# A change to a kernel

A Trainium2 kernel in raw Bass. Each change is traced through the code before it is run; then its result is given, and at the end why.

## The inputs

From the reference program:

~~~python
D_MODEL = 1024
BATCH = 1
SEQ = 512
DEPTH = 2
RG_WIDTH = 1024
RG_BLOCKS = 16
RG_BLOCK_DIM = RG_WIDTH // RG_BLOCKS
CONV_WIDTH = 4
RG_C = 8.0
SB_HEADS = 8
SB_HEAD_DIM = 64
SB_WIDTH = SB_HEADS * SB_HEAD_DIM
FOX_HEADS = 8
FOX_HEAD_DIM = 64
FOX_WIDTH = FOX_HEADS * FOX_HEAD_DIM
N_BRANCHES = 3
D_FF = 2816
Q_BLOCK = 128
N_SUBLAYERS = 3
EPS = 1e-6
IN_SIZES = (RG_WIDTH, RG_WIDTH, 3 * SB_WIDTH, 3 * FOX_WIDTH, FOX_HEADS, N_BRANCHES * D_MODEL)
N_IN = sum(IN_SIZES)
kernel_name = "hybrid_rglru_stickbreak_fox_macaron_adaln"
_drawn_inputs = setup_inputs
def setup_inputs(seed: int = 0) -> dict:
    key = jax.random.key(seed)
    ks = jax.random.split(key, 32)
    f32 = jnp.float32
    L, D = DEPTH, D_MODEL
    def nrm(k, shape, fan_in, mult=1.0):
        return jax.random.normal(k, shape, f32) * (mult * fan_in ** -0.5)
    def gain(k, shape):
        return 1.0 + 0.01 * jax.random.normal(k, shape, f32)
    def small(k, shape):
        return 0.01 * jax.random.normal(k, shape, f32)
    a_c = jax.random.uniform(ks[12], (L, RG_WIDTH), f32, 0.9, 0.999)
    a = a_c ** (1.0 / RG_C)
    rg_lam = jnp.log(a) - jnp.log1p(-a)
    return {
        "x": jax.random.normal(ks[0], (BATCH, SEQ, D), f32),
        "c": jax.random.normal(ks[1], (BATCH, D), f32),
        "ffn1_norm": gain(ks[2], (L, D)),
        "ffn1_w1": nrm(ks[3], (L, D, D_FF), D),
        "ffn1_w3": nrm(ks[4], (L, D, D_FF), D),
        "ffn1_w2": nrm(ks[5], (L, D_FF, D), D_FF),
        "mix_norm": gain(ks[6], (L, D)),
        "w_in": nrm(ks[7], (L, D, N_IN), D),
        "conv_w": nrm(ks[8], (L, CONV_WIDTH, RG_WIDTH), CONV_WIDTH),
        "conv_b": small(ks[9], (L, RG_WIDTH)),
        "rg_wa": nrm(ks[10], (L, RG_BLOCKS, RG_BLOCK_DIM, RG_BLOCK_DIM), RG_BLOCK_DIM),
        "rg_ba": small(ks[11], (L, RG_WIDTH)),
        "rg_wx": nrm(ks[13], (L, RG_BLOCKS, RG_BLOCK_DIM, RG_BLOCK_DIM), RG_BLOCK_DIM),
        "rg_bx": small(ks[14], (L, RG_WIDTH)),
        "rg_lam": rg_lam,
        "fox_bf": jax.random.uniform(ks[15], (L, FOX_HEADS), f32, 2.0, 5.0),
        "merge_b": small(ks[16], (L, N_BRANCHES * D)),
        "w_rg": nrm(ks[17], (L, RG_WIDTH, D), RG_WIDTH),
        "w_sb": nrm(ks[18], (L, SB_WIDTH, D), SB_WIDTH),
        "w_fox": nrm(ks[19], (L, FOX_WIDTH, D), FOX_WIDTH),
        "w_o": nrm(ks[20], (L, D, D), D),
        "ffn2_norm": gain(ks[21], (L, D)),
        "ffn2_w1": nrm(ks[22], (L, D, D_FF), D),
        "ffn2_w3": nrm(ks[23], (L, D, D_FF), D),
        "ffn2_w2": nrm(ks[24], (L, D_FF, D), D_FF),
        "ada_w": nrm(ks[25], (L, D, N_SUBLAYERS * 3 * D), D, 0.1),
        "ada_b": small(ks[26], (L, N_SUBLAYERS * 3 * D)),
        "final_norm": gain(ks[27], (D,)),
        "final_ada_w": nrm(ks[28], (D, 2 * D), D, 0.1),
        "final_ada_b": small(ks[29], (2 * D,)),
    }
def setup_inputs(seed=0):
    import zlib
    import numpy as np
    out = dict(_drawn_inputs(seed))
    spreads = {}
    factors = {'ffn1_norm': 8.0,
     'mix_norm': 7.141,
     'rg_ba': 40.046,
     'rg_bx': 32.16,
     'merge_b': 25.251,
     'ffn2_norm': 27.759,
     'final_norm': 39.027,
     'final_ada_b': 4.052,
     'conv_b': 5.665}
    for name, (base, spread) in spreads.items():
        noise = np.random.default_rng([zlib.crc32(name.encode()), seed]).standard_normal(out[name].shape)
        drawn = base * np.exp(spread * noise) if base else spread * noise
        out[name] = __import__('jax').numpy.asarray(drawn.astype(out[name].dtype))
    for name, factor in factors.items():
        out[name] = (out[name] * factor).astype(out[name].dtype)
    return out
~~~

## The kernel

This version passes the check below. Parts that the changes do not touch are left out, as marked.

~~~python
from contextlib import ExitStack
import concourse.bass as bass
from concourse import mybir
F32 = mybir.dt.float32
F32R = mybir.dt.float32r
ALU = mybir.AluOpType
ACT = mybir.ActivationFunctionType
AX = mybir.AxisListType
P = 128
D = 1024
T = 512
DEPTH = 2
DFF = 2816
KD = D // P
KF = DFF // P
UB = 8
HEADS = 8
PAIRS = HEADS
# ... lines 19 to 24 stand in the diff
U_RG = FFN_UNITS
U_QKV = U_RG + 2 * KD
U_MERGE = U_QKV + 3 * PAIRS
U_WO = U_MERGE + 5 * KD
UNITS = 2 * FFN_UNITS + 88
AHEAD = 3
RAW, RING = 2, 4
assert UNITS % RING == 0 and U_WO + KD == U_FFN[1]
V_NORM1, V_NORM2, V_NORM3 = 0, 8, 16
V_ADAB = 24
V_CONVW = 96
V_CONVB, V_BA, V_BX, V_LAM = 128, 136, 144, 152
V_MERGEB = 160
# ... lines 38 to 48 left out
    def __init__(self, sem, per_layer, before=0):
        self.sem, self.per_layer, self.before = sem, per_layer, before
    def at(self, l, k):
        assert k + self.before > 0
        return l * self.per_layer + k + self.before
def trunk(nc, w_units, ada_w, vecs, wf, wab, c_rows, x_in, out):
    with ExitStack() as ctx:
        def sb(name, shape, dt=F32):
            return ctx.enter_context(nc.sbuf_tensor(name, shape, dt))
        def sig(name, per_layer=0, before=0):
            return Signal(ctx.enter_context(nc.semaphore(name)), per_layer, before)
        x = sb("x", [P, KD, T])
        h_hi = sb("h_hi", [P, KD, T], F32R)
        h_lo = sb("h_lo", [P, KD, T], F32R)
        raw = [sb(f"raw{i}", [P, UB, P]) for i in range(RAW)]
        w_hi = [sb(f"w_hi{i}", [P, UB, P], F32R) for i in range(RING)]
        w_lo = [sb(f"w_lo{i}", [P, UB, P], F32R) for i in range(RING)]
        c_act = sb("c_act", [P, D])
        vec = sb("vec", [P, NV])
        mod = sb("mod", [P, 72])
        nscale = sb("nscale", [P, 3, KD])
        gatec = sb("gatec", [P, KD])
# ... lines 71 to 76 left out
        eps_col = sb("eps_col", [P, 1])
# ... lines 78 to 81 left out
        ones_r = sb("ones_r", [P, P], F32R)
# ... lines 83 to 92 left out
        def at(name, offset, shape, dt=F32):
            size = 4
            for s in shape[1:]:
                size *= s
            assert offset + size <= ARENA, (name, offset + size)
            return nc.alloc_sbuf_tensor_at(name, shape, dt, offset=base + offset)
        g_hi = at("g_hi", 0, [P, KF, T], F32R)
        g_lo = at("g_lo", 45056, [P, KF, T], F32R)
        ada = [at(f"ada{i}", 90112 + 4096 * i, [P, D]) for i in range(2)]
        tmp = [at(f"tmp{i}", 98304 + 2048 * i, [P, T]) for i in range(4)]
        sqsum = at("sqsum", 102400, [P, T])
        rstd = at("rstd", 106496, [P, T])
        ada0 = [at(f"ada0_{i}", 4096 * G0 * i, [P, G0, D]) for i in range(16 // G0)]
        fin = [at(f"fin{i}", 4096 * i, [P, 2, T]) for i in range(KD // 2)]
# ... lines 107 to 135 left out
        mx_hi = at("mx_hi", 65536, [P, KD, T], F32R)
        mx_lo = at("mx_lo", 81920, [P, KD, T], F32R)
        sg = tmp[0:3]
        mx = tmp[3]
        bank = [ctx.enter_context(nc.psum_tensor(f"bank{i}", [P, T], F32)) for i in range(8)]
        BS = 6
        x_loaded = sig("x_loaded")
# ... lines 143 to 146 left out
        raw_loaded = [sig(f"raw_loaded{i}", 16 * UNITS // RAW) for i in range(RAW)]
        ada0_loaded = [sig(f"ada0_loaded{i}") for i in range(16 // G0)]
        ada_loaded = [sig(f"ada_loaded{i}", 16 * 36) for i in range(2)]
        fin_ready = sig("fin_ready")
        out_stored = sig("out_stored")
# ... lines 152 to 154 left out
        unit_hi = sig("unit_hi", UNITS)
        unit_lo = sig("unit_lo", UNITS)
        unit_done = sig("unit_done", UNITS)
        ada_done = sig("ada_done", 72, 16)
# ... lines 159 to 174 stand in the diff
        gl_ready = sig("gl_ready", 2 * KF)
        down_done = sig("down_done", 2 * TILE_ENDS)
        wfh = sig("wfh", 1)
        wfl = sig("wfl", 1)
# ... lines 179 to 182 left out
        conv = sig("conv", 3 * KD)
        xah = sig("xah", KD)
        xal = sig("xal", KD)
        gelu_ready = sig("gelu_ready", KD)
# ... lines 187 to 237 left out
        mx_step = sig("mx_step", 5 * KD)
        mxh = sig("mxh", KD)
        mxl = sig("mxl", KD)
        block = ctx.enter_context(nc.Block())
        @block.sync
        def _(sp):
# ... lines 244 to 252 left out
            for n in range(0, KD, 2):
                sp.dma_start(x[:, n:n + 2, :], x_in[n:n + 2].rearrange("n p t -> p n t")).then_inc(x_loaded.sem, 16)
            for g in range(16 // G0):
                sp.dma_start(ada0[g][:, :, :], ada_w[G0 * g:G0 * g + G0].rearrange("n p t -> p n t"))\
                    .then_inc(ada0_loaded[g].sem, 16)
                if 2 <= g < 2 + RAW:
                    sp.dma_start(raw[g - 2][:, :, :], w_units[g - 2]).then_inc(raw_loaded[g - 2].sem, 16)
            with sp.Fori(0, DEPTH) as l:
                for u in range(RAW, UNITS + RAW):
                    load_unit(l, u)
                    if u == 4:
                        sp.dma_start(wf_raw[:, :, :], wf[l]).then_inc(wf_loaded.sem, 16)
# ... lines 265 to 269 left out
                    if u == U_RG + 4:
                        sp.wait_ge(unit_done.sem, unit_done.at(l, U_RG))
                        sp.dma_start(wab_raw[:, :, :, :], wab[l]).then_inc(wab_loaded.sem, 16)
                    if u == U_FFN[1] + 1:
                        sp.wait_ge(sg_ready.sem, sg_ready.at(l, 3 * KD))
                        sp.dma_start(vec[:, :], vecs[l + 1]).then_inc(vec_loaded.sem, 16)
                    if u == U_FFN[1] + 5:
# ... lines 277 to 289 stand in the diff
                if i:
                    gp.wait_ge(consts.sem, i)
                fn().then_inc(consts.sem, 1)
            f = tmp
# ... lines 294 to 303 left out
            def lo(l, u):
                gp.wait_ge(unit_hi.sem, unit_hi.at(l, u + 1))
                s = u % RING
                nc.gpsimd.tensor_tensor(w_lo[s][:, :, :], raw[u % RAW][:, :, :], w_hi[s][:, :, :].bitcast(F32),
                                        ALU.subtract).then_inc(unit_lo.sem, 1)
            def wab_lo_part(l, c):
                gp.wait_ge(wabh.sem, wabh.at(l, c + 1))
                nc.gpsimd.tensor_tensor(wab_lo[c % 2][:, :, :], wab_raw[:, c, :, :],
                                        wab_hi[c % 2][:, :, :].bitcast(F32), ALU.subtract).then_inc(wabl.sem, 1)
            with gp.Fori(0, DEPTH) as l:
                for u in range(UNITS):
                    lo(l, u)
                    if U_RG + 3 <= u < U_RG + 3 + 2 * KD and (u - U_RG) % 2 == 1:
                        wab_lo_part(l, (u - U_RG - 3) // 2)
            for u in range(AHEAD):
                lo(DEPTH, u)
        @block.scalar
        def _(act):
            A = nc.scalar.activation
            def tick(l, u):
                n = u + AHEAD
                slot = n % RAW
                act.wait_ge(raw_loaded[slot].sem, raw_loaded[slot].at(l, 16 * (n // RAW + 1)))
# ... lines 327 to 358 stand in the diff
                    act.wait_ge(unit_done.sem, unit_done.at(l, u0 + 2 * f + 2))
                    if f >= 2:
                        act.wait_ge(g_ready.sem, g_ready.at(l, s * KF + f - 1))
                    A(tmp[f % 2][:, :], bank[2 * (f % 2)][:, :], ACT.Silu).then_inc(silu_ready.sem, 1)
# ... lines 363 to 380 stand in the diff
                    act.wait_ge(ix_ready.sem, ix_ready.at(l, c - 1))
                A(xa[c % 2][:, :], bank[2 * (c % 2)][:, :], ACT.Identity, bias=vec[:, V_CONVB + c:V_CONVB + c + 1],
                  scale=vec[:, V_CONVW + 24 + c:V_CONVW + 25 + c]).then_inc(xa0_ready.sem, 1)
                tick(l, u + 1)
# ... lines 385 to 388 left out
                A(wab_hi[c % 2][:, :, :], wab_raw[:, c, :, :], ACT.Copy).then_inc(wabh.sem, 1)
                act.wait_ge(unit_done.sem, unit_done.at(l, u + 2))
                if c >= 4:
                    act.wait_ge(yal.sem, yal.at(l, c - 3))
                A(gel[c % 4][:, :], bank[2 * (c % 2) + 1][:, :], ACT.Gelu_apprx_tanh).then_inc(gelu_ready.sem, 1)
            def rg_2(l, c0, nxt):
                both = (c0, c0 + 1)
                tick(l, U_RG + 2 * c0 + 4)
# ... lines 397 to 475 left out
            def fx_1(l, p, e):
                n = 2 * (p - 4) + e
                act.wait_ge(max_ready.sem, max_ready.at(l, TT * n + TT))
                for i in range(TT):
                    b, o = FX_AT[i]
                    A(e_f[e][:, 512 * b + o:512 * b + o + P * (i + 1)], bank[ZB[e][b]][:, o:o + P * (i + 1)], ACT.Exp,
                      bias=negmax[:, e, i:i + 1], accum_out=psums[:, e, i:i + 1]).then_inc(p_ready.sem, 1)
# ... lines 483 to 487 left out
            def y_round(l, p):
# ... lines 489 to 491 left out
                A(yb_hi[:, p, :], bank[7][:, :], ACT.Copy).then_inc(ybh.sem, 1)
            def merge(l, n):
                u = U_MERGE + 5 * n
                for g in range(3):
                    tick(l, u + g)
                    act.wait_ge(unit_done.sem, unit_done.at(l, u + g + 1))
                    if n:
                        act.wait_ge(mx_step.sem, mx_step.at(l, 5 * n))
                    A(sg[g][:, :], bank[g][:, :], ACT.Sigmoid,
                      bias=vec[:, V_MERGEB + 8 * g + n:V_MERGEB + 8 * g + n + 1]).then_inc(sg_ready.sem, 1)
                tick(l, u + 3)
                tick(l, u + 4)
                act.wait_ge(mx_step.sem, mx_step.at(l, 5 * n + 5))
                A(mx_hi[:, n, :], mx[:, :], ACT.Copy).then_inc(mxh.sem, 1)
            act.wait_ge(c_loaded.sem, 16)
            A(c_act[:, :], c_act[:, :], ACT.Silu).then_inc(silu_c.sem, 1)
            act.wait_ge(consts.sem, 8)
            for dst, src in ((ident_r, ident[:, :]), (ntri_r, tmp[0][:, 128:256]), (nones_r, tmp[0][:, 0:128]),
                             (ones_r, tmp[0][:, 256:384]), (mask_sb, tmp[1][:, 128:256]),
                             (mask_fx, tmp[1][:, 256:384])):
                A(dst[:, :], src, ACT.Copy).then_inc(consts_v.sem, 1)
            A(pick[:, :], ident[:, 0:HEADS], ACT.Copy).then_inc(consts_v.sem, 1)
# ... lines 514 to 531 stand in the diff
                A(spc[:, 1, :], spc[:, 0, :], ACT.Exp).then_inc(sp_exp.sem, 1)
                nc.scalar.preload_act_table_set("gelu_apprx_tanh_and_others")
                for c in range(0, KD, 2):
                    rg_1(l, c)
                    rg_1(l, c + 1)
                    rg_2(l, c, "gelu_apprx_tanh_and_others" if c + 2 < KD else "natural_log_exp_and_others")
# ... lines 538 to 540 left out
                for p in range(PAIRS):
                    first, second = (sb_1, sb_2) if p < 4 else (fx_1, fx_2)
                    first(l, p, 0)
                    v_round(l, p)
                    if p + 1 < PAIRS:
                        first(l, p, 1)
# ... lines 547 to 552 left out
                    else:
                        first(l, p, 1)
                        second(l, p, 0)
                        second(l, p, 1)
                        y_round(l, p)
                nc.scalar.preload_act_table_set("sigmoid_and_others")
                for n in range(KD):
# ... lines 560 to 579 stand in the diff
            def ada_tile(l, a):
                col = (a + 16) % 72
                dve.wait_ge(ada_loaded[a % 2].sem, ada_loaded[a % 2].at(l, 16 * (a // 2 + 1)))
                V.tensor_tensor_reduce(ada[a % 2][:, :], ada[a % 2][:, :], c_act[:, :], 1.0, 0.0, ALU.mult, ALU.add,
                                       mod[:, col:col + 1]).then_inc(ada_done.sem, 1)
            def mod_bias(l, a1, c0, c1):
                dve.wait_ge(ada_done.sem, ada_done.at(l, a1))
                V.tensor_tensor(mod[:, c0:c1], mod[:, c0:c1], vec[:, V_ADAB + c0:V_ADAB + c1],
                                ALU.add).then_inc(mod_set.sem, 1)
            def scale_col(l, k, vnorm, group):
                dve.wait_ge(mod_set.sem, mod_set.at(l, k))
                V.scalar_tensor_tensor(out=nscale[:, group, :], in0=mod[:, 24 * group + 8:24 * group + 16], scalar=1.0,
                                       in1=vec[:, vnorm:vnorm + 8], op0=ALU.add,
                                       op1=ALU.mult).then_inc(nscale_set.sem, 1)
            def gate_col(l, s, group, half):
# ... lines 595 to 623 stand in the diff
                tiles = (lambda u: [u] if u < 56 else []) if s == 0 else (
                    lambda u: [56 + u - 6] if 6 <= u < 22 else [])
                def gl(f):
                    dve.wait_ge(gh_ready.sem, gh_ready.at(l, s * KF + f + 1))
                    V.tensor_tensor(g_lo[:, f, :], tmp[2 + f % 2][:, :], g_hi[:, f, :].bitcast(F32),
                                    ALU.subtract).then_inc(gl_ready.sem, 1)
                for f in range(KF):
# ... lines 631 to 633 left out
                    dve.wait_ge(silu_ready.sem, silu_ready.at(l, s * KF + f + 1))
                    if f >= 2:
                        dve.wait_ge(gl_ready.sem, gl_ready.at(l, s * KF + f - 1))
                    V.tensor_tensor(tmp[2 + f % 2][:, :], tmp[f % 2][:, :], bank[2 * (f % 2) + 1][:, :],
                                    ALU.mult).then_inc(g_ready.sem, 1)
                    if f:
                        gl(f - 1)
                gl(KF - 1)
# ... lines 642 to 644 left out
                    dve.wait_ge(mod_set.sem, mod_set.at(l, 1))
                    gate_col(l, 0, 0, 0.5)
                else:
                    gate_col(l, 2, 2, 0.5)
# ... lines 649 to 660 stand in the diff
                            ada_tile(l, a)
                if s == 0:
# ... lines 663 to 668 stand in the diff
                for j in range(3):
                    if j:
                        dve.wait_ge(conv.sem, conv.at(l, 3 * c + j))
                    V.scalar_tensor_tensor(out=xa[s][:, 3 - j:T], in0=bank[2 * s][:, 0:T - 3 + j],
                                           scalar=vec[:, V_CONVW + 8 * j + c:V_CONVW + 8 * j + c + 1],
                                           in1=xa[s][:, 3 - j:T], op0=ALU.mult, op1=ALU.add).then_inc(conv.sem, 1)
                dve.wait_ge(conv.sem, conv.at(l, 3 * c + 3))
# ... lines 676 to 679 left out
                V.tensor_tensor(xa_lo[s][:, :], xa[s][:, :], xa_hi[s][:, :].bitcast(F32),
                                ALU.subtract).then_inc(xal.sem, 1)
            def rg_2(l, c0):
# ... lines 683 to 687 left out
                for c in both:
                    s = c % 2
                    dve.wait_ge(a_ready.sem, a_ready.at(l, c + 1))
                    V.tensor_tensor(asq[s][:, :], gr[s][:, :], gr[s][:, :], ALU.mult).then_inc(asq_ready.sem, 1)
# ... lines 692 to 820 left out
            def merge(l, n):
                u = U_MERGE + 5 * n
                m0 = 5 * n
                if n:
                    dve.wait_ge(mxl.sem, mxl.at(l, n))
                dve.wait_ge(sg_ready.sem, sg_ready.at(l, 3 * n + 3))
                dve.wait_ge(unit_done.sem, unit_done.at(l, u + 4))
                V.tensor_tensor(mx[:, :], sg[0][:, :], bank[3][:, :], ALU.mult).then_inc(mx_step.sem, 1)
                dve.wait_ge(unit_done.sem, unit_done.at(l, u + 5))
                for g in (1, 2):
                    V.tensor_tensor(sg[g][:, :], sg[g][:, :], bank[3 + g][:, :], ALU.mult).then_inc(mx_step.sem, 1)
                dve.wait_ge(mx_step.sem, mx_step.at(l, m0 + 2))
                V.tensor_tensor(mx[:, :], mx[:, :], sg[1][:, :], ALU.add).then_inc(mx_step.sem, 1)
                dve.wait_ge(mx_step.sem, mx_step.at(l, m0 + 4))
                V.tensor_tensor(mx[:, :], mx[:, :], sg[2][:, :], ALU.add).then_inc(mx_step.sem, 1)
                dve.wait_ge(mxh.sem, mxh.at(l, n + 1))
                V.tensor_tensor(mx_lo[:, n, :], mx[:, :], mx_hi[:, n, :].bitcast(F32),
                                ALU.subtract).then_inc(mxl.sem, 1)
            V.memset(eps_col[:, :], EPS).then_inc(consts_v.sem, 1)
            V.memset(one_col[:, :], 1.0).then_inc(consts_v.sem, 1)
            dve.wait_ge(silu_c.sem, 1)
            dve.wait_ge(vec_loaded.sem, 16)
            def ada_tile_0(a):
                g, i = divmod(a, G0)
# ... lines 845 to 861 stand in the diff
                                ALU.subtract).then_inc(wfl.sem, 1)
                softplus_lambda(l)
                for c in range(0, KD, 2):
                    rg_1(l, c)
# ... lines 866 to 875 left out
                for p in range(PAIRS):
# ... lines 877 to 889 left out
                    split(l, p, 0)
                    split(l, p, 1)
                    if p + 1 < PAIRS:
                        k_rest(l, p + 1)
# ... lines 894 to 908 stand in the diff
                nc.tensor.matmul(o, wh, xh, start=start, stop=False, skip_group_check=True)
                nc.tensor.matmul(o, wh, xl, start=False, stop=False, skip_group_check=True)
                return nc.tensor.matmul(o, wl, xh, start=False, stop=stop, skip_group_check=True)
            def unit(l, u, bnk, hi, lo):
                s = u % RING
                pe.wait_ge(unit_lo.sem, unit_lo.at(l, u + 1))
# ... lines 915 to 943 stand in the diff
                        pe.wait_ge(unit_lo.sem, unit_lo.at(l, u0 + 2 * KF + u + 1))
# ... lines 945 to 951 stand in the diff
                    if j == UB - 1:
# ... lines 953 to 959 stand in the diff
                if c == 1:
                    pe.wait_ge(fx_step.sem, fx_step.at(l, 1))
                if c >= 2:
                    pe.wait_ge(i_ready.sem, i_ready.at(l, c - 1))
                for j in range(2):
                    i = mm3(bank[4 + 2 * (c % 2) + j][:, :], wab_hi[c % 2][:, j, :], wab_lo[c % 2][:, j, :],
                            xa_hi[c % 2][:, :], xa_lo[c % 2][:, :], True, True)
                i.then_inc(gates_done.sem, 1)
            def scores(l, p, e):
                r = slice(HD * e, HD * e + HD)
                n = 2 * p + e
                if p == 0:
                    if e == 0:
                        pe.wait_ge(i_ready.sem, i_ready.at(l, KD))
                    else:
                        pe.wait_ge(gelu_ready.sem, gelu_ready.at(l, KD))
# ... lines 976 to 987 left out
                for i in order:
                    b, o = (SB_AT if p < 4 else FX_AT)[i]
                    begins = o == 0
                    if p < 4:
# ... lines 992 to 995 left out
                        last = nc.tensor.matmul(dst[:, 0:P], ident_r[:, :], mask_sb[:, :], start=False, stop=False,
                                                skip_group_check=True)
# ... lines 998 to 1055 left out
            def qkv(l, p, j):
                if p == 0:
                    if j == 1:
                        pe.wait_ge(gelu_ready.sem, gelu_ready.at(l, KD - 1))
                    else:
                        pe.wait_ge(conv.sem, conv.at(l, 3 * (KD - 1 + j // 2)))
                else:
# ... lines 1063 to 1083 stand in the diff
                        gates(l, c)
                qkv(l, 0, 0)
                qkv(l, 0, 1)
                qkv(l, 0, 2)
                for p in range(PAIRS):
# ... lines 1089 to 1104 left out
                for n in range(KD):
                    u = U_MERGE + 5 * n
                    for g in range(3):
                        if n:
                            pe.wait_ge(sg_ready.sem, sg_ready.at(l, 3 * n - 2 + g))
                        unit(l, u + g, bank[g][:, :], h_hi, h_lo)
                    if n == 0:
                        pe.wait_ge(yal.sem, yal.at(l, KD))
                    if n:
                        pe.wait_ge(mx_step.sem, mx_step.at(l, 5 * n))
                    unit(l, u + 3, bank[3][:, :], ya_hi, ya_lo)
                    if n == 0:
                        pe.wait_ge(ybl.sem, ybl.at(l, PAIRS))
                    s = (u + 4) % RING
                    pe.wait_ge(unit_lo.sem, unit_lo.at(l, u + 5))
                    for j in range(KD):
                        i = mm3(bank[4 + j // 4][:, :], w_hi[s][:, j, :], w_lo[s][:, j, :], yb_hi[:, j, :],
# ... lines 1122 to 1134 stand in the diff
    return j if p == 0 else 0
def WO_BANK(n):
    return n % 4
def _layout(inputs):
    import numpy as np
    g = {k: np.asarray(v, dtype=v.dtype) for k, v in inputs.items()}
    def cols(w):
        k, n = w.shape
        return w.reshape(k // P, P, n // P, P).transpose(2, 1, 0, 3)
    units = np.zeros((DEPTH * UNITS + RAW, P, UB, P), np.float32)
    for l in range(DEPTH):
        o = l * UNITS
        def ffn(u, w1, w3, w2):
            units[u:u + 2 * KF:2] = cols(w1)
            units[u + 1:u + 2 * KF:2] = cols(w3)
            d = cols(w2).transpose(0, 2, 1, 3).reshape(-1, UB, P, P)
            units[u + 2 * KF:u + FFN_UNITS] = d.transpose(0, 2, 1, 3)
# ... lines 1152 to 1208 left out
~~~

## The check

Each version is built for the chip and then run in the instruction-level simulator with its race detector on. The run must end, and the outputs must be finite and agree with the reference within bounds. A version can fail by a data race, a semaphore race, a deadlock, NaN or inf, wrong values, a read of memory that it has not written, or a refusal by the build. The simulator fills memory that was never written with NaN and refuses most reads of bytes that still belong to an earlier tile. The race detector takes semaphore waits and drains, with what follows from them, as order. Queue order serves between TensorE's matmuls and transposes, except in the row-tile case below; on another engine it does not order a compute instruction's write after an earlier compute instruction's read, whatever the distance. It also counts as data races, when nothing orders them, two engines on one PSUM bank and 32-partition quadrant, reads included; two matmuls from different row tiles of one tiling mode into one bank and quadrant; and two Pool instructions in which different Q7 cores both read or both write the same 16 partitions, the cores being counted from each operand's start partition. A wait on an engine's compute instruction covers its earlier compute instructions. Most reads of SBUF or PSUM bytes last written under another tensor's name are refused, padding included.

## Change 1, to the kernel above

~~~diff
--- before.py
+++ after.py
@@ -19,6 +19,7 @@
 HD = 64
 TT = T // P
 EPS = 1e-6
+HALF = (slice(0, T // 2), slice(T // 2, T))
 NEG = -(2.0 ** 100)
 FFN_UNITS = 2 * KF + KF * KD // UB
 U_FFN = (0, FFN_UNITS + 88)
@@ -159,16 +160,17 @@
         mod_set = sig("mod_set", 3, 1)
         nscale_set = sig("nscale_set", 3, 1)
         gate_set = sig("gate_set", 3)
-        x_ready = sig("x_ready", 24, 0)
-        sq_ready = sig("sq_ready", 24, 8)
-        sqsum_ready = sig("sqsum_ready", 21, 7)
-        sumsq = sig("sumsq", 3, 1)
-        ln_ready = sig("ln_ready", 3, 1)
-        rstd_ready = sig("rstd_ready", 3, 1)
-        xr_ready = sig("xr_ready", 24, 0)
-        hf_ready = sig("hf_ready", 24, 0)
-        hh_ready = sig("hh_ready", 24, 0)
-        hl_ready = sig("hl_ready", 24, 0)
+        x_ready = sig("x_ready", 27)
+        sq_ready = sig("sq_ready", 27, 9)
+        sqsum_ready = sig("sqsum_ready", 24, 8)
+        half_done = sig("half_done", 3)
+        sumsq = sig("sumsq", 6, 2)
+        ln_ready = sig("ln_ready", 6, 2)
+        rstd_ready = sig("rstd_ready", 6, 2)
+        xr_ready = sig("xr_ready", 48)
+        hf_ready = sig("hf_ready", 48)
+        hh_ready = sig("hh_ready", 48)
+        hl_ready = sig("hl_ready", 48)
         silu_ready = sig("silu_ready", 2 * KF)
         g_ready = sig("g_ready", 2 * KF)
         gh_ready = sig("gh_ready", 2 * KF)
@@ -277,13 +279,14 @@
                         sp.wait_ge(unit_done.sem, unit_done.at(l, U_WO + KD))
                     if U_FFN[1] + 10 <= u < U_FFN[1] + 26:
                         load_ada(l, 56 + u - U_FFN[1] - 10)
-            for u in range(RAW, AHEAD):
+            for u in range(RAW, AHEAD + 1):
                 load_unit(DEPTH, u, u)
-            for n in range(0, KD, 2):
-                sp.wait_ge(fin_ready.sem, n + 2)
-                sp.dma_start(out[n:n + 2].rearrange("n p t -> p n t"), fin[n // 2][:, :, :])\
-                    .then_inc(out_stored.sem, 16)
-            sp.wait_ge(out_stored.sem, 16 * KD // 2)
+            for h in range(2):
+                for n in range(0, KD, 2):
+                    sp.wait_ge(fin_ready.sem, KD * h + n + 2)
+                    sp.dma_start(out[n:n + 2, :, HALF[h]].rearrange("n p t -> p n t"), fin[n // 2][:, :, HALF[h]])\
+                        .then_inc(out_stored.sem, 16)
+            sp.wait_ge(out_stored.sem, 16 * KD)
         @block.gpsimd
         def _(gp):
             def const(i, fn):
@@ -327,32 +330,33 @@
                 if n >= RING:
                     act.wait_ge(unit_done.sem, unit_done.at(l, n - RING + 1))
                 A(w_hi[n % RING][:, :, :], raw[slot][:, :, :], ACT.Copy).then_inc(unit_hi.sem, 1)
-            def square(l, m, n):
+            def square(l, m, n, cols=slice(0, T), h=0):
                 if n >= 3:
-                    act.wait_ge(sqsum_ready.sem, sqsum_ready.at(l, 7 * m + n - 2))
-                A((tmp[n % 2] if n else sqsum)[:, :], x[:, n, :], ACT.Square).then_inc(sq_ready.sem, 1)
-            def norm(l, m):
-                nc.scalar.preload_act_table_set("natural_log_exp_and_others")
-                act.wait_ge(sumsq.sem, sumsq.at(l, m + 1))
-                A(rstd[:, :], bank[BS][:, :], ACT.Ln, bias=eps_col[:, 0:1], scale=1.0 / D).then_inc(ln_ready.sem, 1)
-                act.wait_ge(ln_ready.sem, ln_ready.at(l, m + 1))
-                A(rstd[:, :], rstd[:, :], ACT.Exp, scale=-0.5).then_inc(rstd_ready.sem, 1)
-            def h_round(l, m, group):
+                    act.wait_ge(sqsum_ready.sem, sqsum_ready.at(l, 8 * m + n - 2))
+                A((tmp[n % 2] if n else sqsum)[:, cols], x[:, n, cols], ACT.Square).then_inc(sq_ready.sem, 1)
+            def norm(l, m, h):
+                act.wait_ge(sumsq.sem, sumsq.at(l, 2 * m + h + 1))
+                A(rstd[:, HALF[h]], bank[BS][:, HALF[h]], ACT.Ln, bias=eps_col[:, 0:1], scale=1.0 / D)\
+                    .then_inc(ln_ready.sem, 1)
+                act.wait_ge(ln_ready.sem, ln_ready.at(l, 2 * m + h + 1))
+                A(rstd[:, HALF[h]], rstd[:, HALF[h]], ACT.Exp, scale=-0.5).then_inc(rstd_ready.sem, 1)
+            def h_round(l, m, group, h):
                 act.wait_ge(nscale_set.sem, nscale_set.at(l, m + 1))
                 for k in range(KD):
-                    j = 8 * (m + 1) + k
+                    j = 16 * (m + 1) + 8 * h + k
                     act.wait_ge(xr_ready.sem, xr_ready.at(l, j + 1))
+                    shift, scale = mod[:, 24 * group + k:24 * group + k + 1], nscale[:, group, k:k + 1]
+                    A(h_hi[:, k, HALF[h]], tmp[k % 2][:, HALF[h]], ACT.Identity, bias=shift,
+                      scale=scale).then_inc(hh_ready.sem, 1)
                     if k >= 2:
                         act.wait_ge(hl_ready.sem, hl_ready.at(l, j - 1))
-                    A(tmp[2 + k % 2][:, :], tmp[k % 2][:, :], ACT.Identity,
-                      bias=mod[:, 24 * group + k:24 * group + k + 1],
-                      scale=nscale[:, group, k:k + 1]).then_inc(hf_ready.sem, 1)
-                    A(h_hi[:, k, :], tmp[k % 2][:, :], ACT.Identity, bias=mod[:, 24 * group + k:24 * group + k + 1],
-                      scale=nscale[:, group, k:k + 1]).then_inc(hh_ready.sem, 1)
+                    A(tmp[2 + k % 2][:, HALF[h]], tmp[k % 2][:, HALF[h]], ACT.Identity, bias=shift,
+                      scale=scale).then_inc(hf_ready.sem, 1)
             def ffn(l, s):
                 u0 = U_FFN[s]
                 for f in range(KF):
-                    tick(l, u0 + 2 * f)
+                    if f:
+                        tick(l, u0 + 2 * f)
                     tick(l, u0 + 2 * f + 1)
                     if f:
                         g_round(l, s, f - 1)
@@ -363,18 +367,29 @@
                 tick(l, u0 + 2 * KF)
                 g_round(l, s, KF - 1)
                 u = 2 * KF + 1
-                for n in range(KD):
+                for n in range(KD - 1):
                     while u < 2 * KF + ((n + 1) * KF + UB - 1) // UB:
                         tick(l, u0 + u)
                         u += 1
-                    act.wait_ge(x_ready.sem, x_ready.at(l, 16 * s + n + 1))
+                    act.wait_ge(x_ready.sem, x_ready.at(l, 18 * s + n + 1))
                     square(l, 2 * s, n)
+                nc.scalar.preload_act_table_set("natural_log_exp_and_others")
+                act.wait_ge(x_ready.sem, x_ready.at(l, 18 * s + 8))
+                square(l, 2 * s, KD - 1, HALF[0])
+                tick(l, u0 + FFN_UNITS - 2)
+                norm(l, 2 * s, 0)
+                tick(l, u0 + FFN_UNITS - 1)
+                if s == 0:
+                    h_round(l, 0, 1, 0)
+                act.wait_ge(x_ready.sem, x_ready.at(l, 18 * s + 9))
+                square(l, 2 * s, KD - 1, HALF[1])
+                tick(l, u0 + FFN_UNITS)
             def g_round(l, s, f):
                 act.wait_ge(g_ready.sem, g_ready.at(l, s * KF + f + 1))
                 A(g_hi[:, f, :], tmp[2 + f % 2][:, :], ACT.Copy).then_inc(gh_ready.sem, 1)
             def rg_1(l, c):
                 u = U_RG + 2 * c
-                if c % 2 or c == 0:
+                if c % 2:
                     tick(l, u)
                 act.wait_ge(unit_done.sem, unit_done.at(l, u + 1))
                 if c >= 2:
@@ -514,18 +529,23 @@
             act.wait_ge(consts_v.sem, 9)
             A(pick[QUAD:2 * QUAD, :], ident[QUAD:2 * QUAD, QUAD:QUAD + HEADS], ACT.Copy).then_inc(consts_v.sem, 1)
             act.wait_ge(consts_v.sem, 10)
-            for n in range(KD):
-                act.wait_ge(x_loaded.sem, 16 * KD // 2)
+            nc.scalar.preload_act_table_set("natural_log_exp_and_others")
+            act.wait_ge(x_loaded.sem, 16 * KD // 2)
+            for n in range(KD - 1):
                 square(0, -1, n)
-            for u in range(-AHEAD, 0):
+            square(0, -1, KD - 1, HALF[0])
+            square(0, -1, KD - 1, HALF[1])
+            norm(0, -1, 0)
+            for u in range(-AHEAD, 1):
                 tick(0, u)
-            norm(0, -1)
             with act.Fori(0, DEPTH) as l:
-                h_round(l, -1, 0)
+                h_round(l, -1, 0, 0)
+                norm(l, -1, 1)
+                h_round(l, -1, 0, 1)
                 nc.scalar.preload_act_table_set("silu_and_others")
                 ffn(l, 0)
-                norm(l, 0)
-                h_round(l, 0, 1)
+                norm(l, 0, 1)
+                h_round(l, 0, 1, 1)
                 act.wait_ge(wf_loaded.sem, wf_loaded.at(l, 16))
                 A(wf_hi[:, :, :], wf_raw[:, :, :], ACT.Copy).then_inc(wfh.sem, 1)
                 act.wait_ge(sp_step.sem, sp_step.at(l, 1))
@@ -560,20 +580,32 @@
                     merge(l, n)
                 for n in range(KD):
                     tick(l, U_WO + n)
-                    if n % 2 == 1:
+                    if n % 2 == 1 and n < KD - 1:
                         for i in (n - 1, n):
-                            act.wait_ge(x_ready.sem, x_ready.at(l, 8 + i + 1))
+                            act.wait_ge(x_ready.sem, x_ready.at(l, 9 + i + 1))
                             square(l, 1, i)
-                norm(l, 1)
-                h_round(l, 1, 2)
+                act.wait_ge(x_ready.sem, x_ready.at(l, 9 + 7))
+                square(l, 1, KD - 2)
+                nc.scalar.preload_act_table_set("natural_log_exp_and_others")
+                act.wait_ge(x_ready.sem, x_ready.at(l, 9 + 8))
+                square(l, 1, KD - 1, HALF[0])
+                norm(l, 1, 0)
+                tick(l, U_FFN[1])
+                h_round(l, 1, 2, 0)
+                act.wait_ge(x_ready.sem, x_ready.at(l, 9 + 9))
+                square(l, 1, KD - 1, HALF[1])
+                norm(l, 1, 1)
+                h_round(l, 1, 2, 1)
                 nc.scalar.preload_act_table_set("silu_and_others")
                 ffn(l, 1)
-                norm(l, 2)
             act.wait_ge(nscale_set.sem, nscale_set.at(DEPTH, 0))
-            for k in range(KD):
-                act.wait_ge(xr_ready.sem, xr_ready.at(DEPTH, k + 1))
-                A(fin[k // 2][:, k % 2, :], fin[k // 2][:, k % 2, :], ACT.Identity, bias=mod[:, k:k + 1],
-                  scale=nscale[:, 0, k:k + 1]).then_inc(fin_ready.sem, 1)
+            for h in range(2):
+                if h:
+                    norm(DEPTH, -1, 1)
+                for k in range(KD):
+                    act.wait_ge(xr_ready.sem, xr_ready.at(DEPTH, 8 * h + k + 1))
+                    t = fin[k // 2][:, k % 2, HALF[h]]
+                    A(t, t, ACT.Identity, bias=mod[:, k:k + 1], scale=nscale[:, 0, k:k + 1]).then_inc(fin_ready.sem, 1)
         @block.vector
         def _(dve):
             V = nc.vector
@@ -595,29 +627,31 @@
                 V.tensor_scalar(gatec[:, :], mod[:, 24 * group + 16:24 * group + 24], 1.0, half, ALU.add,
                                 ALU.mult).then_inc(gate_set.sem, 1)
                 dve.wait_ge(gate_set.sem, gate_set.at(l, s + 1))
-            def square_add(l, m, n):
+            def square_add(l, m, n, cols=slice(0, T), h=0):
                 if n == 0:
                     return
-                dve.wait_ge(sq_ready.sem, sq_ready.at(l, 8 * m + n + 1))
+                dve.wait_ge(sq_ready.sem, sq_ready.at(l, 9 * m + n + h + 1))
                 if n > 1:
-                    dve.wait_ge(sqsum_ready.sem, sqsum_ready.at(l, 7 * m + n - 1))
-                V.tensor_tensor(sqsum[:, :], sqsum[:, :], tmp[n % 2][:, :], ALU.add).then_inc(sqsum_ready.sem, 1)
-            def h_tiles(l, m):
-                dve.wait_ge(rstd_ready.sem, rstd_ready.at(l, m + 1))
+                    dve.wait_ge(sqsum_ready.sem, sqsum_ready.at(l, 8 * m + n + h - 1))
+                V.tensor_tensor(sqsum[:, cols], sqsum[:, cols], tmp[n % 2][:, cols],
+                                ALU.add).then_inc(sqsum_ready.sem, 1)
+            def h_tiles(l, m, h):
+                dve.wait_ge(rstd_ready.sem, rstd_ready.at(l, 2 * m + h + 1))
+                j0 = 16 * (m + 1) + 8 * h
                 def rest(k):
-                    j = 8 * (m + 1) + k
-                    dve.wait_ge(hh_ready.sem, hh_ready.at(l, j + 1))
-                    V.tensor_tensor(h_lo[:, k, :], tmp[2 + k % 2][:, :], h_hi[:, k, :].bitcast(F32),
-                                    ALU.subtract).then_inc(hl_ready.sem, 1)
+                    dve.wait_ge(hf_ready.sem, hf_ready.at(l, j0 + k + 1))
+                    V.tensor_tensor(h_lo[:, k, HALF[h]], tmp[2 + k % 2][:, HALF[h]],
+                                    h_hi[:, k, HALF[h]].bitcast(F32), ALU.subtract).then_inc(hl_ready.sem, 1)
                 for k in range(KD):
                     if k >= 2:
-                        dve.wait_ge(hh_ready.sem, hh_ready.at(l, 8 * (m + 1) + k - 1))
-                    V.tensor_tensor(tmp[k % 2][:, :], x[:, k, :], rstd[:, :], ALU.mult).then_inc(xr_ready.sem, 1)
+                        dve.wait_ge(hf_ready.sem, hf_ready.at(l, j0 + k - 1))
+                    V.tensor_tensor(tmp[k % 2][:, HALF[h]], x[:, k, HALF[h]], rstd[:, HALF[h]],
+                                    ALU.mult).then_inc(xr_ready.sem, 1)
                     if k:
                         rest(k - 1)
                 rest(KD - 1)
-            def x_add(l, j, bnk, n):
-                V.scalar_tensor_tensor(out=x[:, n, :], in0=bnk, scalar=gatec[:, n:n + 1], in1=x[:, n, :],
+            def x_add(bnk, n, cols=slice(0, T)):
+                V.scalar_tensor_tensor(out=x[:, n, cols], in0=bnk[:, cols], scalar=gatec[:, n:n + 1], in1=x[:, n, cols],
                                        op0=ALU.mult, op1=ALU.add).then_inc(x_ready.sem, 1)
             def ffn(l, s):
                 u0 = U_FFN[s]
@@ -649,12 +683,12 @@
                     dve.wait_ge(vec_loaded.sem, vec_loaded.at(l, 16))
                     mod_bias(l, 72, 0, 16)
                     scale_col(l, 3, V_NORM1, 0)
-                for n in range(KD):
+                for n in range(KD - 1):
                     if n in INSIDE:
                         dve.wait_ge(down_done.sem, down_done.at(l, s * TILE_ENDS + INSIDE.index(n) + 1))
                     else:
                         dve.wait_ge(unit_done.sem, unit_done.at(l, u0 + 2 * KF + (n + 1) * KF // UB))
-                    x_add(l, 16 * s + n, bank[4 + n % 2][:, :], n)
+                    x_add(bank[4 + n % 2], n)
                     square_add(l, 2 * s, n)
                     if s == 0:
                         for a in ada_tiles[2 * n:2 * n + 2]:
@@ -663,6 +697,14 @@
                     mod_bias(l, 56, 24, 72)
                     scale_col(l, 2, V_NORM2, 1)
                     scale_col(l, 2, V_NORM3, 2)
+                dve.wait_ge(half_done.sem, half_done.at(l, 2 * s + 1))
+                x_add(bank[5], KD - 1, HALF[0])
+                square_add(l, 2 * s, KD - 1, HALF[0], 0)
+                if s == 0:
+                    h_tiles(l, 0, 0)
+                dve.wait_ge(unit_done.sem, unit_done.at(l, u0 + FFN_UNITS))
+                x_add(bank[7], KD - 1, HALF[1])
+                square_add(l, 2 * s, KD - 1, HALF[1], 1)
             def rg_1(l, c):
                 s = c % 2
                 dve.wait_ge(xa0_ready.sem, xa0_ready.at(l, c + 1))
@@ -845,17 +887,21 @@
                 dve.wait_ge(ada0_loaded[g].sem, 16)
                 V.tensor_tensor_reduce(ada0[g][:, i, :], ada0[g][:, i, :], c_act[:, :], 1.0, 0.0, ALU.mult, ALU.add,
                                        mod[:, a:a + 1]).then_inc(ada_done.sem, 1)
-            for n in range(KD):
+            for n in range(KD - 1):
                 square_add(0, -1, n)
                 ada_tile_0(n)
+            for h in range(2):
+                square_add(0, -1, KD - 1, HALF[h], h)
+            ada_tile_0(KD - 1)
             for a in range(KD, 16):
                 ada_tile_0(a)
             mod_bias(0, 0, 0, 16)
             scale_col(0, 0, V_NORM1, 0)
             with dve.Fori(0, DEPTH) as l:
-                h_tiles(l, -1)
+                h_tiles(l, -1, 0)
+                h_tiles(l, -1, 1)
                 ffn(l, 0)
-                h_tiles(l, 0)
+                h_tiles(l, 0, 1)
                 gate_col(l, 1, 1, 1.0)
                 dve.wait_ge(wfh.sem, wfh.at(l, 1))
                 V.tensor_tensor(wf_lo[:, :, :], wf_raw[:, :, :], wf_hi[:, :, :].bitcast(F32),
@@ -894,15 +940,24 @@
                     y_rest(l, p)
                 for n in range(KD):
                     merge(l, n)
-                for n in range(KD):
+                for n in range(KD - 1):
                     dve.wait_ge(unit_done.sem, unit_done.at(l, U_WO + n + 1))
-                    x_add(l, 8 + n, bank[WO_BANK(n)][:, :], n)
+                    x_add(bank[WO_BANK(n)], n)
                     square_add(l, 1, n)
-                h_tiles(l, 1)
+                dve.wait_ge(half_done.sem, half_done.at(l, 2))
+                x_add(bank[WO_BANK(KD - 1)], KD - 1, HALF[0])
+                square_add(l, 1, KD - 1, HALF[0], 0)
+                h_tiles(l, 1, 0)
+                dve.wait_ge(unit_done.sem, unit_done.at(l, U_WO + KD))
+                x_add(bank[4], KD - 1, HALF[1])
+                square_add(l, 1, KD - 1, HALF[1], 1)
+                h_tiles(l, 1, 1)
                 ffn(l, 1)
-            dve.wait_ge(rstd_ready.sem, rstd_ready.at(DEPTH, 0))
-            for k in range(KD):
-                V.tensor_tensor(fin[k // 2][:, k % 2, :], x[:, k, :], rstd[:, :], ALU.mult).then_inc(xr_ready.sem, 1)
+            for h in range(2):
+                dve.wait_ge(rstd_ready.sem, rstd_ready.at(DEPTH, -2 + h + 1))
+                for k in range(KD):
+                    V.tensor_tensor(fin[k // 2][:, k % 2, HALF[h]], x[:, k, HALF[h]], rstd[:, HALF[h]],
+                                    ALU.mult).then_inc(xr_ready.sem, 1)
         @block.tensor
         def _(pe):
             def mm3(o, wh, wl, xh, xl, start, stop):
@@ -915,29 +970,54 @@
                 for k in range(KD):
                     i = mm3(bnk, w_hi[s][:, k, :], w_lo[s][:, k, :], hi[:, k, :], lo[:, k, :], k == 0, k == KD - 1)
                 i.then_inc(unit_done.sem, 1)
-            def pair(l, u, b0, b1, hi, lo, ready=None, first=0):
+            def pair(l, u, b0, b1, hi, lo, ready=None):
                 pe.wait_ge(unit_lo.sem, unit_lo.at(l, u + 2))
                 for k in range(KD):
                     if ready:
-                        pe.wait_ge(ready.sem, ready.at(l, first + k + 1))
+                        pe.wait_ge(ready.sem, ready.at(l, k + 1))
                     for j, b in ((0, b0), (1, b1)):
                         s = (u + j) % RING
                         i = mm3(bank[b][:, :], w_hi[s][:, k, :], w_lo[s][:, k, :], hi[:, k, :], lo[:, k, :], k == 0,
                                 k == KD - 1)
                         if k == KD - 1:
                             i.then_inc(unit_done.sem, 1)
-            def sum_squares(l, m):
-                pe.wait_ge(sqsum_ready.sem, sqsum_ready.at(l, 7 * m + 7))
-                nc.tensor.matmul(bank[BS][:, :], ones_r[:, :].bitcast(F32), sqsum[:, :], start=True,
-                                 stop=True).then_inc(sumsq.sem, 1)
+            def after_norm(l, u, m):
+                for h in range(2):
+                    for f in range(2):
+                        if h == 0:
+                            pe.wait_ge(unit_lo.sem, unit_lo.at(l, u + 2 * f + 2))
+                        for k in range(KD):
+                            if h == 0 and f == 1 and k == 3:
+                                sum_squares(l, m, 1)
+                            e = 16 * (m + 1) + 8 * h + k + 1
+                            if f == 0:
+                                pe.wait_ge(hh_ready.sem, hh_ready.at(l, e))
+                            for j in (2 * f, 2 * f + 1):
+                                for w in (w_hi, w_lo):
+                                    nc.tensor.matmul(bank[j][:, HALF[h]], w[(u + j) % RING][:, k, :],
+                                                     h_hi[:, k, HALF[h]], start=h == 0 and k == 0 and w is w_hi,
+                                                     stop=False, skip_group_check=True)
+                            if f == 0:
+                                pe.wait_ge(hl_ready.sem, hl_ready.at(l, e))
+                            for j in (2 * f, 2 * f + 1):
+                                i = nc.tensor.matmul(bank[j][:, HALF[h]], w_hi[(u + j) % RING][:, k, :],
+                                                     h_lo[:, k, HALF[h]], start=False, stop=k == KD - 1,
+                                                     skip_group_check=True)
+                                if h == 1 and k == KD - 1:
+                                    i.then_inc(unit_done.sem, 1)
+            def sum_squares(l, m, h):
+                pe.wait_ge(sqsum_ready.sem, sqsum_ready.at(l, 8 * m + 7 + h))
+                if h:
+                    pe.wait_ge(ln_ready.sem, ln_ready.at(l, 2 * m + 1))
+                nc.tensor.matmul(bank[BS][:, HALF[h]], ones_r[:, :].bitcast(F32), sqsum[:, HALF[h]], start=h == 0,
+                                 stop=True, skip_group_check=True).then_inc(sumsq.sem, 1)
             def ffn(l, s):
                 u0 = U_FFN[s]
-                for f in range(KF):
-                    if f >= 2:
-                        pe.wait_ge(g_ready.sem, g_ready.at(l, s * KF + f - 1))
-                    pair(l, u0 + 2 * f, 2 * (f % 2), 2 * (f % 2) + 1, h_hi, h_lo,
-                         hl_ready if f == 0 else None, 16 * s)
-                for b in range(KD * KF):
+                after_norm(l, u0, 2 * s - 1)
+                for f in range(2, KF):
+                    pe.wait_ge(g_ready.sem, g_ready.at(l, s * KF + f - 1))
+                    pair(l, u0 + 2 * f, 2 * (f % 2), 2 * (f % 2) + 1, h_hi, h_lo)
+                for b in range((KD - 1) * KF):
                     n, k = divmod(b, KF)
                     u, j = divmod(b, UB)
                     if j == 0:
@@ -945,7 +1025,7 @@
                     if n == 0:
                         pe.wait_ge(gl_ready.sem, gl_ready.at(l, s * KF + k + 1))
                     if k == 0 and n >= 2:
-                        pe.wait_ge(x_ready.sem, x_ready.at(l, 16 * s + n - 1))
+                        pe.wait_ge(x_ready.sem, x_ready.at(l, 18 * s + n - 1))
                     sl = (2 * KF + u0 + u) % RING
                     i = mm3(bank[4 + n % 2][:, :], w_hi[sl][:, j, :], w_lo[sl][:, j, :], g_hi[:, k, :], g_lo[:, k, :],
                             k == 0, k == KF - 1)
@@ -953,7 +1033,21 @@
                         i.then_inc(unit_done.sem, 1)
                     elif k == KF - 1:
                         i.then_inc(down_done.sem, 1)
-                sum_squares(l, 2 * s)
+                pe.wait_ge(x_ready.sem, x_ready.at(l, 18 * s + KD - 2))
+                for h in range(2):
+                    for k in range(KF):
+                        u, j = divmod((KD - 1) * KF + k, UB)
+                        if j == 0 and h == 0:
+                            pe.wait_ge(unit_lo.sem, unit_lo.at(l, u0 + 2 * KF + u + 1))
+                        if h == 1 and k == 10:
+                            sum_squares(l, 2 * s, 0)
+                        sl = (2 * KF + u0 + u) % RING
+                        i = mm3(bank[5 + 2 * h][:, HALF[h]], w_hi[sl][:, j, :], w_lo[sl][:, j, :],
+                                g_hi[:, k, HALF[h]], g_lo[:, k, HALF[h]], k == 0, k == KF - 1)
+                        if h == 1 and j == UB - 1:
+                            i.then_inc(unit_done.sem, 1)
+                        if h == 0 and k == KF - 1:
+                            i.then_inc(half_done.sem, 1)
             def gates(l, c):
                 pe.wait_ge(xal.sem, xal.at(l, c + 1))
                 pe.wait_ge(wabl.sem, wabl.at(l, c + 1))
@@ -1063,21 +1157,21 @@
                     pe.wait_ge((vt_ready, ql, kl)[j].sem, (vt_ready, ql, kl)[j].at(l, p + (0 if j == 0 else 1)))
                 unit(l, U_QKV + 3 * p + j, bank[QKV_BANK(p, j)][:, :], h_hi, h_lo)
             pe.wait_ge(consts_v.sem, 10)
-            sum_squares(0, -1)
+            sum_squares(0, -1, 0)
             with pe.Fori(0, DEPTH) as l:
                 ffn(l, 0)
-                pair(l, U_RG, 0, 1, h_hi, h_lo, hl_ready, 8)
+                after_norm(l, U_RG, 0)
                 pe.wait_ge(wfl.sem, wfl.at(l, 1))
                 for k in range(KD):
                     i = mm3(bank[7][0:HEADS, :], wf_hi[:, k, :], wf_lo[:, k, :], h_hi[:, k, :], h_lo[:, k, :], k == 0,
                             k == KD - 1)
                 i.then_inc(foxf_done.sem, 1)
-                for c in range(1, KD):
-                    if c >= 2:
-                        pe.wait_ge(conv.sem, conv.at(l, 3 * (c - 1)))
+                gates(l, 0)
+                gates(l, 1)
+                for c in range(2, KD):
+                    pe.wait_ge(conv.sem, conv.at(l, 3 * (c - 1)))
                     unit(l, U_RG + 2 * c, bank[2 * (c % 2)][:, :], h_hi, h_lo)
-                    if c >= 2:
-                        pe.wait_ge(gelu_ready.sem, gelu_ready.at(l, c - 1))
+                    pe.wait_ge(gelu_ready.sem, gelu_ready.at(l, c - 1))
                     unit(l, U_RG + 2 * c + 1, bank[2 * (c % 2) + 1][:, :], h_hi, h_lo)
                     if c % 2:
                         gates(l, c - 1)
@@ -1122,13 +1216,21 @@
                                 yb_lo[:, j, :], j % 4 == 0, j % 4 == 3)
                     i.then_inc(unit_done.sem, 1)
                 pe.wait_ge(sg_ready.sem, sg_ready.at(l, 3 * KD))
-                for n in range(0, KD, 2):
-                    if n == 2:
-                        pe.wait_ge(mx_step.sem, mx_step.at(l, 5 * KD))
+                pair(l, U_WO, WO_BANK(0), WO_BANK(1), mx_hi, mx_lo, mxl)
+                pe.wait_ge(mx_step.sem, mx_step.at(l, 5 * KD))
+                for n in range(2, KD - 1):
                     if n >= 4:
-                        pe.wait_ge(x_ready.sem, x_ready.at(l, 8 + n - 2))
-                    pair(l, U_WO + n, WO_BANK(n), WO_BANK(n + 1), mx_hi, mx_lo, mxl if n == 0 else None)
-                sum_squares(l, 1)
+                        pe.wait_ge(x_ready.sem, x_ready.at(l, 9 + n - 3))
+                    unit(l, U_WO + n, bank[WO_BANK(n)][:, :], mx_hi, mx_lo)
+                pe.wait_ge(x_ready.sem, x_ready.at(l, 9 + KD - 4))
+                pe.wait_ge(unit_lo.sem, unit_lo.at(l, U_WO + KD))
+                for h, b in ((0, WO_BANK(KD - 1)), (1, 4)):
+                    sl = (U_WO + KD - 1) % RING
+                    for k in range(KD):
+                        i = mm3(bank[b][:, HALF[h]], w_hi[sl][:, k, :], w_lo[sl][:, k, :], mx_hi[:, k, HALF[h]],
+                                mx_lo[:, k, HALF[h]], k == 0, k == KD - 1)
+                    i.then_inc((half_done, unit_done)[h].sem, 1)
+                sum_squares(l, 1, 0)
                 ffn(l, 1)
 ZB = [(4, 5, 6), (1, 2, 3)]
 def QKV_BANK(p, j):
~~~

### Trace

1. Hunks in diff order.
 - `HALF` splits the columns 0:256 and 256:512.
 - Signals: x_ready 27 per layer, sq_ready 27 (+9), sqsum_ready 24 (+8), new half_done 3, sumsq/ln_ready/rstd_ready 6 (+2), xr/hf/hh/hl 48.
 - SP: one more tail `load_unit`; output is stored in halves.
 - ACT: `square`, `norm`, `h_round` take columns or a half; the ffn tail splits tile 7; ticks move; rg_1 loses its c == 0 tick; prologue, WO tail and final stage are split.
 - DVE: `square_add`, `h_tiles`, `x_add` by columns; the ffn tail uses banks 5 and 7, WO uses banks 3 and 4; the final loop is split.
 - PE: `after_norm` on banks 0-3, split `sum_squares` on bank 6, split down tile 7, `gates` moved, WO split.

2. x_ready, sq_ready, sqsum_ready. Each stage gives x_ready 7 full adds and 2 halves = 9, three stages = 27. sq_ready is 9 per norm, with 9 before the loop. sqsum gets n = 1..6 and two halves = 8. Square 7 waits 8m + 5, so add 5 has read tmp[1]. `square_add` for 7 waits 8m + 6 + h. The constants agree.

3. Do the tmp buffers race across halves? `h_tiles` writes tmp[0][half 0] at k = 0. DVE itself read that in add 6, and queue order does not cover it. It waits rstd_ready, which follows ln_ready and sumsq; PE waited sqsum_ready 8m + 7 before that. tmp[1][half 0] is covered by the same count. For half 1 the count is 8m + 8. At k = 2 `h_tiles` waits hf_ready for k = 0, and hf is issued after hh. ACT writes tmp[2 + k%2] after hl_ready j - 1, which is rest(k - 2). ACT's square of half 1 touches only tmp[1][256:512] while half 0 is in h_round. The columns are disjoint.

4. Bank 6. `sum_squares(..., 0)` has start=True and clears the bits of the whole bank; half 1 has start=False onto clear bits, so it overwrites, as the PSUM page of the Trainium skill states. PE waits `ln_ready.at(l, 2 * m + 1)` before half 1, so ACT's Ln read of half 0 does not meet that write in the same bank. `after_norm` puts nothing else in bank 6.

5. `after_norm` banks 0-3: start only at h == 0, k == 0 with w_hi; half 1 again finds clear bits. hh_ready is waited per k for h_hi, hl_ready for h_lo. unit_done rises in the order j = 0,1 then 2,3. It holds four ring slots: w for u + 3 comes from tick(u). ACT issues tick(0) in the prologue, `tick(l, u0 + FFN_UNITS)` before the second half of the mixer norm, and `tick(l, U_FFN[1])` in the WO tail. So unit_lo u + 4 can be met before PE needs `sum_squares(l, m, 1)` at k == 3.

6. Down tile 7. (KD - 1) * KF = 154, so u = 19 starts at j = 2, and units 19, 20, 21 end only in h == 1. ACT's tick(u0 + 63) loads unit 66 and waits unit_done 63, that is units through u = 18: met. tick(u0 + 64) waits 64, met at h = 1, k = 5. tick(u0 + 65) waits 65, met at k = 13. Half 1 has no wait except sqsum_ready 7, which needs half_done, DVE and ACT's square of half 0; that square is before tick(u0 + 64) and tick(u0 + 65). No cycle.
 Bank 5 is reused after x_ready 18s + 6, which includes x_add 5. Bank 7's read in x_add is followed by square and sqsum 8, awaited by `after_norm` before foxf.

7. WO tail. n = 4..6 wait x_ready 9 + n - 3, the add of n - 4. Tile 7 waits 13, so bank 3 is free. Half 1 goes to bank 4, whose merge reads are covered by mx_step 5 * KD. half_done counts per layer: ffn 1, WO 2, ffn 3. tick(U_WO + 7) waits unit 6, which needs only x_add 2 and square 1. This progresses.

8. fin overlaps g_hi: fin[k//2][:, k%2, half 0] is g_hi[:, k, half 0]. DVE has already waited unit_done FFN_UNITS in `ffn(l, 1)`, so PE's reads are over. fin_ready 8h + n + 2 and out_stored 16 * 8 agree with the stores.

9. Gates: gates(0) and gates(1) now precede units of c = 2. gates(1) needs wabl 2, produced by Pool after lo(U_RG + 5), which needs tick(U_RG + 2) in ACT's rg_1(1); unit_done for U_RG..U_RG + 3 is already reached by `after_norm`. It can be met. The incrementer of fx_step and the full list of ada_tiles are in left-out lines.

10. sumsq: do the producers match the consumers? PE before the loop: `sum_squares(0, -1, 0)` gives 1. Per layer: `after_norm(l, u0, -1)` half 1; ffn 0 tail half 0 of m = 0; `after_norm(l, U_RG, 0)` half 1; `sum_squares(l, 1, 0)`; `after_norm` m = 1 half 1; ffn 1 tail half 0 of m = 2. That is 6. Two layers give 12, in all 13.
 ACT: norm(0,-1,0) is 1; each layer has (-1,1), (0,0), (0,1), (1,0), (1,1), (2,0) = 6; then `norm(DEPTH, -1, 1)`. That is 14.

11. The last wait: `sumsq.at(l, 2 * m + h + 1)` with l = 2, m = -1, h = 1 is 2*6 + 0 + 2 = 14. Does PE issue a half-1 sum after the loop? The last PE hunk ends `sum_squares(l, 1, 0)`, `ffn(l, 1)`, then directly `ZB = ...` at module level. The half-1 sum occurs only inside `after_norm`, and none follows the last ffn. The semaphore stays at 13.

12. Consequence: ACT finishes fin half 0 and stops at sumsq 14. DVE waits `rstd_ready.at(DEPTH, 0)` = 14 and gets 13. SP's store of half 1 waits fin_ready 10, with 8 reached. PE has ended, so nothing can release them.

13. Weighing: the reuse of tmp, banks 4-7 and the ring is ordered by the lines found. The missing final half-1 sum of squares is certain on every schedule. The forecast is a hang at the final normalisation, with ACT, DVE and SP waiting for ever.

Verdict before the run: it deadlocks (chance of passing: 3 in 100).

### Result

The version deadlocked.

~~~text
DeadlockException: Deadlock detected!
simulate(): machine quiescent with 23 timeline(s) still parked — deadlock:
  core 0 I-16298: parked on SemWait { wait: SyncWait { sync_type: semaphore, id: 97, ant_name: Some("barrier_Pool_Activation_PE_DVE_SP_release"), wait_mode: sem_ge_imm, wait_value: Some(1), wait_reg: None }, receive_overhead_ns: 12 }
  core 0 I-16304: parked on SemWait { wait: SyncWait { sync_type: semaphore, id: 96, ant_name: Some("barrier_Pool_Activation_PE_DVE_SP_gather"), wait_mode: sem_ge_imm, wait_value: Some(4), wait_reg: None }, receive_overhead_ns: 8 }
  core 0 I-2524: parked on SemWait { wait: SyncWait { sync_type: semaphore, id: 117, ant_name: Some("fin_ready"), wait_mode: sem_ge_imm, wait_value: Some(10), wait_reg: None }, receive_overhead_ns: 0 }
  core 0 I-6346: parked on SemWait { wait: SyncWait { sync_type: semaphore, id: 133, ant_name: Some("sumsq"), wait_mode: sem_ge_imm, wait_value: Some(14), wait_reg: None }, receive_overhead_ns: 8 }
[cut]
~~~

## Trying a fix

Steps 10 and 11 found this fault. The printed part of the cut message shows `sumsq` parked at 14, ACT's `norm(DEPTH, -1, 1)`, and `fin_ready` parked at 10, SP's first half-1 store. A repair must supply PE's missing `sum_squares(DEPTH, -1, 1)` after the loop.

~~~diff
--- before.py
+++ after.py
@@ -1233,4 +1233,5 @@
                 sum_squares(l, 1, 0)
                 ffn(l, 1)
+            sum_squares(DEPTH, -1, 1)
 ZB = [(4, 5, 6), (1, 2, 3)]
 def QKV_BANK(p, j):
~~~

The new sum waits `sqsum_ready` 48 + 0 + 8 = 56, which the last half add reaches, and `ln_ready` 12 - 1 + 2 = 13, the Ln of half 0. It raises `sumsq` to 14. Bank 6 has clear bits in the half-1 columns, so `start=False` overwrites. No space or count grows. The remaining risk is a race or wrong value in the final half-1 stage, which has not yet run; its waits and columns look complete. Chance of passing: 88 in 100.

The patched version passed the check.

The pass confirms that the missing second-half sum was what stopped the final norm, and that the half-1 stage then ends with right values; the patched version was not run on a chip. The patch cures the fault and gives up nothing of the change. The forecast's "No space or count grows" is wrong on counts: the new matmul raises `sumsq` once more, from 13 to 14.

## Why change 1 failed

A wait for at least a count can pass only if the program issues increments that add up to that count. The rule follows from the code, and the run bore it out. Before the change each norm had one whole-width `sum_squares`, and `ffn` ended with `sum_squares(l, 2 * s)`, so the last norm needed nothing after the loop.

A chip would hang too, since the hang page of the Trainium skill names unsatisfiable semaphore waits as a cause (not run).

The trace in hindsight. Steps 10 and 11 decided it, and both hold: producers were counted against ACT's waits, and the end of PE's program was then read for a half-1 sum. Step 12's account of SP agrees with the message.

Step 9 left the incrementer of `fx_step` and the list of `ada_tiles` open, since those lines are not printed. The patched version keeps the gates, ring, bank and WO orders unchanged, so its pass settles in the simulator the doubts raised in steps 3 to 9. No second fault showed.

To carry over. When an increment that a wait needs is issued inside a later stage's routine, as the second half-sum is here, count the producers against the waits past the last loop trip too, where that stage may not follow.
